# Modulated transformer layer with two FFNs, attention, convolution and final norm

A Trainium2 kernel in Tile, and a series of changes to it. Each change is traced through the code, then its result is given.

The kernel runs one conditioned layer over 1024 tokens in two blocks, `L0` and `L1`, plus a 256-token context block `CX`: a first FFN, a mix of attention and a three-tap convolution, a second FFN and a final norm. Most matmul operands are split into a high and a low float32r part, and the products are summed in PSUM; the tensor engine multiplies and transposes, the scalar and vector engines evacuate, split and normalise, and the sync queue issues the DMAs. Attention runs 16 groups of 128 queries by four heads, and `back` for one group is interleaved with `soft` for the next. SBUF is reused through named one-slot tags such as `A2` and `X0a`, and PSUM through the tags `in`, `o` and `m` with 4, 3 and 1 buffers. A new tenant of a slot waits until every access to the earlier tenant is done, and the semaphores are generated from these dependencies.

## The inputs

The reference program's inputs, by name, type and shape:

~~~text
x: float32 [1, 1024, 1024]
c: float32 [1, 1024]
ctx: float32 [1, 256, 1024]
c_ctx: float32 [1024]
w_ada: float32 [1, 1024, 9216]
b_ada: float32 [1, 9216]
norm_ffn1: float32 [1, 1024]
w_ffn1_in: float32 [1, 1024, 5632]
w_ffn1_out: float32 [1, 2816, 1024]
norm_mix: float32 [1, 1024]
w_mix_in: float32 [1, 1024, 2304]
q_norm: float32 [1, 64]
k_norm: float32 [1, 64]
conv_w: float32 [1, 3, 512]
attn_out_norm: float32 [1, 512]
conv_out_norm: float32 [1, 512]
w_mix_out: float32 [1, 1024, 1024]
norm_ffn2: float32 [1, 1024]
w_ffn2_in: float32 [1, 1024, 5632]
w_ffn2_out: float32 [1, 2816, 1024]
final_norm: float32 [1024]
~~~

## The kernel

This version passes the check below.

~~~python
from contextlib import ExitStack
import concourse.bass as bass
from concourse import mybir
from concourse._compat import with_exitstack
F32 = mybir.dt.float32
F32R = mybir.dt.float32r
AF = mybir.ActivationFunctionType
ALU = mybir.AluOpType
AX = mybir.AxisListType
P = 128
D = 1024
KD = D // P
SEQ = 1024
CTX = 256
DFF = 2816
NF = DFF // P
HD = 64
EPS = 1e-6
SCALE = HD ** -0.5
NKEY = SEQ + CTX
NKT = NKEY // P
@with_exitstack
def layer_kernel(
    ctx: ExitStack,
    tc,
    x_d,
    c_d,
    ctx_d,
    cctx_d,
    wada_d,
    bada_d,
    nf1_d,
    wi1_d,
    wo1_d,
    nmix_d,
    wmi_d,
    qn_d,
    kn_d,
    conv_d,
    an_d,
    cn_d,
    wmo_d,
    nf2_d,
    wi2_d,
    wo2_d,
    fin_d,
    const_d,
    rope_d,
    out_d,
):
    nc = tc.nc
    pe, act, dve, sp = nc.tensor, nc.scalar, nc.vector, nc.sync
    base = ctx.enter_context(tc.tile_pool(name="base", bufs=1))
    wp = ctx.enter_context(tc.tile_pool(name="wp", bufs=1))
    tp = ctx.enter_context(tc.tile_pool(name="tp", bufs=1))
    def slot(tag, shape, dt, name):
        return base.tile(shape, dt, tag=tag, name=name)
    def t2(name, shape=None, dt=F32):
        return tp.tile(shape or [P, 512], dt, tag="t2", name=name, bufs=6)
    cst = base.tile([P, 148], F32, name="cst")
    sp.dma_start(cst, const_d)
    ident = cst[:, 0:128]
    ones1 = cst[:, 128:129]
    blk2 = cst[:, 130:132]
    epst = base.tile([P, 1], F32, name="epst")
    dve.memset(epst, EPS)
    oh = base.tile([P, 4, 4], F32R, name="oh")
    ohf = cst[:, 132:148].rearrange("p (a b) -> p a b", a=4)
    act.copy(oh, ohf)
    rows = tp.tile([P, P], F32, tag="t2", name="rows", bufs=6)
    crow = tp.tile([16, P], F32, tag="t2", name="crow", bufs=6)
    sp.dma_start(crow[0:8, :], c_d.rearrange("o (a b) -> (o a) b", b=P))
    sp.dma_start(crow[8:16, :], cctx_d.rearrange("(a b) -> a b", b=P))
    dve.memset(rows, 0.0)
    r0 = 0
    off = {}
    for nm, ap, n in (
        ("b", bada_d, 72), ("nf1", nf1_d, 8), ("nmix", nmix_d, 8), ("nf2", nf2_d, 8),
        ("fin", fin_d, 8), ("an", an_d, 4), ("cn", cn_d, 4),
    ):
        src = ap.rearrange("o (a b) -> (o a) b", b=P) if nm != "fin" else ap.rearrange("(a b) -> a b", b=P)
        sp.dma_start(rows[r0:r0 + n, :], src)
        off[nm] = r0
        r0 += n
    sp.dma_start(rows[r0:r0 + 12, :], conv_d.rearrange("t (a b) -> (t a) b", b=P))
    off["cw"] = r0
    r0 += 12
    for nm, ap in (("qn", qn_d), ("kn", kn_d)):
        sp.dma_start(rows[r0:r0 + 1, 0:64], ap)
        sp.dma_start(rows[r0:r0 + 1, 64:128], ap)
        off[nm] = r0
        r0 += 1
    cols = base.tile([P, P], F32, name="cols")
    cs = base.tile([P, 2, 8], F32, name="cs")
    mod = base.tile([P, 2, 9, 8], F32, name="mod")
    amod = base.tile([P, 2, 3, 8], F32, name="amod")
    qgain = base.tile([P, 1], F32, name="qgain")
    def col(nm, i=0, n=1):
        return cols[:, off[nm] + i:off[nm] + i + n]
    xs_d = [tc.dram_tile([P, KD, 512], F32, name=f"xs{b}") for b in range(2)]
    psum = ctx.enter_context(tc.tile_pool(name="ps", bufs=1, space=bass.MemoryType.PSUM))
    psbufs = {"in": 4, "o": 3, "m": 1}
    def ps(tag, shape, name):
        return psum.tile(shape, F32, tag=tag, name=name, bufs=psbufs[tag])
    pt0 = ps("m", [P, 16], "pt0")
    pe.transpose(pt0, crow[0:16, :], ident[0:16, 0:16])
    act.activation(cs.rearrange("p a b -> p (a b)"), pt0, AF.Silu)
    pt1 = ps("m", [P, P], "pt1")
    pe.transpose(pt1, rows, ident)
    dve.tensor_copy(cols, pt1)
    dve.tensor_scalar(qgain, col("qn"), SCALE, None, op0=ALU.mult)
    def raw(name):
        return wp.tile([P, 1024], F32, tag="raw", name=name, bufs=3)
    def finish_mod(j, ms):
        for m in ms:
            if m in (1, 4, 7):
                i = (1, 4, 7).index(m)
                nm = ("nf1", "nmix", "nf2")[i]
                dve.scalar_tensor_tensor(amod[:, j, i, :], mod[:, j, m, :], 1.0, col(nm, 0, 8),
                                         op0=ALU.add, op1=ALU.mult)
            if m in (2, 8):
                dve.tensor_scalar(mod[:, j, m, :], mod[:, j, m, :], 0.5, None, op0=ALU.mult)
    def ada_head_steps():
        pm = [ps("in", [2, 512], f"pm{i}") for i in range(4)]
        for k in range(KD):
            for m in range(2):
                w = raw("wa")
                sp.dma_start(w, wada_d[k * P:(k + 1) * P, m * D:(m + 1) * D])
                for hh in range(2):
                    pe.matmul(pm[2 * m + hh], cs[:, :, k], w[:, hh * 512:(hh + 1) * 512],
                              start=(k == 0), stop=(k == KD - 1))
            yield
        mrow = slot("A3", [2, 4, 512], F32, "mrow")
        for i in range(4):
            act.copy(mrow[:, i, :], pm[i])
        pc = ps("m", [P, 2, 8, 2], "pc")
        for m in range(2):
            for d in range(8):
                pe.transpose(pc[:, m, d, :], mrow[:, 2 * m + d // 4, (d % 4) * P:(d % 4 + 1) * P],
                             ident[0:2, 0:2])
        for j in range(2):
            dve.tensor_tensor(mod[:, j, 0:2, :], pc[:, :, :, j],
                              col("b", 0, 16).rearrange("p (m d) -> p m d", m=2), op=ALU.add)
            finish_mod(j, (0, 1))
        yield
    def ada_steps(pairs):
        n = len(pairs)
        acc = slot("A2", [P, n, 1024], F32, "acc")
        for m in sorted(set(m for _, m in pairs)):
            idx = [i for i, (_, mm) in enumerate(pairs) if mm == m]
            for k in range(KD):
                w = raw("wa")
                sp.dma_start(w, wada_d[k * P:(k + 1) * P, m * D:(m + 1) * D])
                for i in idx:
                    j = pairs[i][0]
                    if k == 0:
                        dve.tensor_scalar(acc[:, i, :], w, cs[:, j, k:k + 1], None, op0=ALU.mult)
                    else:
                        dve.scalar_tensor_tensor(acc[:, i, :], w, cs[:, j, k:k + 1], acc[:, i, :],
                                                 op0=ALU.mult, op1=ALU.add)
                yield
        rowt = slot("A3", [n, 2, 512], F32, "rowt")
        for hh in range(2):
            pr = ps("m", [n, 512], "pr")
            for i in range(n):
                hi = t2("ahi", dt=F32R)
                lo = t2("alo", dt=F32R)
                a = acc[:, i, hh * 512:(hh + 1) * 512]
                act.copy(hi, a)
                dve.tensor_tensor(lo, a, hi.bitcast(F32), op=ALU.subtract)
                pe.matmul(pr, oh[:, i, 0:n], hi, start=(i == 0), stop=False)
                pe.matmul(pr, oh[:, i, 0:n], lo, start=False, stop=(i == n - 1))
            act.copy(rowt[:, hh, :], pr)
            yield
        pc = ps("m", [P, 8, n], "pc2")
        for d in range(8):
            pe.transpose(pc[:, d, :], rowt[:, d // 4, (d % 4) * P:(d % 4 + 1) * P], ident[0:n, 0:n])
        for i, (j, m) in enumerate(pairs):
            dve.tensor_tensor(mod[:, j, m, :], pc[:, :, i], col("b", 8 * m, 8), op=ALU.add)
        for i, (j, m) in enumerate(pairs):
            finish_mod(j, (m,))
        yield
    class Blk:
        pass
    def mkblk(name, N, j, t0, xtags, htags):
        b = Blk()
        b.name, b.N, b.j, b.t0, b.htags = name, N, j, t0, htags
        if len(xtags) == 2:
            b.x = [slot(t, [P, 4, N], F32, f"x_{name}") for t in xtags]
        else:
            t = slot(xtags[0], [P, 8, N], F32, f"x_{name}")
            b.x = [t[:, 0:4, :], t[:, 4:8, :]]
        return b
    def xd(b, d):
        return b.x[d // 4][:, d % 4, :]
    def load_x(b, src):
        for t in range(b.N // P):
            xt = tp.tile([P, 1024], F32, tag="hh", name="xtok", bufs=2)
            sp.dma_start(xt, src[t * P:(t + 1) * P, :])
            for half in range(2):
                pt = ps("o", [P, 4, P], "ptx")
                for d in range(4):
                    pe.transpose(pt[:, d, :], xt[:, (half * 4 + d) * P:(half * 4 + d + 1) * P], ident)
                act.copy(b.x[half][:, :, t * P:(t + 1) * P], pt)
            yield
    def rstd_bcast(s, N, nfeat, name):
        nt = N // P
        ss = ps("m", [P, nt], "ss")
        for t in range(nt):
            pe.matmul(ss[:, t:t + 1], s[:, t * P:(t + 1) * P], ones1, start=True, stop=True)
        sd = tp.tile([P, nt], F32, tag="sd", name="sd", bufs=2)
        act.activation(sd, ss, AF.Sqrt, scale=1.0 / nfeat, bias=epst)
        rs = tp.tile([P, nt], F32, tag="rs", name="rs", bufs=2)
        dve.reciprocal(rs, sd)
        rb = ps("m", [P, N], "rb")
        for t in range(nt):
            pe.matmul(rb[:, t * P:(t + 1) * P], rs[:, t:t + 1].to_broadcast([P, P]), ident,
                      start=True, stop=True)
        r = tp.tile([P, N], F32, tag="rbs", name="rbs", bufs=1)
        act.copy(r, rb)
        return r
    def sumsq(chunks, N):
        s = t2("ssum", [P, N])
        act.activation(s, chunks[0], AF.Square)
        for ch in chunks[1:]:
            q = t2("sq", [P, N])
            act.activation(q, ch, AF.Square)
            dve.tensor_tensor(s, s, q, op=ALU.add)
        return s
    def split_h(b, dt_name):
        hi = slot(b.htags[0], [P, KD, b.N], F32R, f"h{b.name}h")
        lo = slot(b.htags[1], [P, KD, b.N], F32R, f"h{b.name}l")
        return hi, lo
    def norm_mod_steps(b, which):
        N = b.N
        s = t2("ssum", [P, N])
        act.activation(s, xd(b, 0), AF.Square)
        for d in range(1, KD):
            q = t2("sq", [P, N])
            act.activation(q, xd(b, d), AF.Square)
            dve.tensor_tensor(s, s, q, op=ALU.add)
            if d % 2 == 1:
                yield
        r = rstd_bcast(s, N, D, b.name)
        yield
        hi, lo = split_h(b, "h")
        sh = (0, 3, 6)[which]
        for d in range(KD):
            t = t2("nt", [P, N])
            dve.scalar_tensor_tensor(t, xd(b, d), amod[:, b.j, which, d:d + 1], r,
                                     op0=ALU.mult, op1=ALU.mult)
            bias = mod[:, b.j, sh, d:d + 1]
            act.activation(hi[:, d, :], t, AF.Identity, bias=bias)
            dve.scalar_tensor_tensor(lo[:, d, :], t, bias, hi[:, d, :].bitcast(F32),
                                     op0=ALU.add, op1=ALU.subtract)
            if d % 2 == 1:
                yield
        b.h = (hi, lo)
        yield
    def norm_mod(b, which):
        for _ in norm_mod_steps(b, which):
            pass
    def wunit(src, shape3, name):
        r = raw("wr")
        rv = r.rearrange("p (a b) -> p a b", a=shape3) if shape3 else r
        sp.dma_start(rv, src)
        w = wp.tile([P, 2, 1024], F32R, tag="wu", name=name, bufs=5)
        act.copy(w[:, 0, :], r)
        dve.tensor_tensor(w[:, 1, :], r, w[:, 0, :].bitcast(F32), op=ALU.subtract)
        return w
    def wcols(w_d, c0, name):
        return wunit(w_d[:, c0:c0 + P].rearrange("(k p) c -> p k c", p=P), KD, name)
    def wrows(w_d, r0, name):
        return wunit(w_d[r0:r0 + P, :], None, name)
    def proj(pt, w, b):
        hi, lo = b.h
        for k in range(KD):
            wh = w[:, 0, k * P:(k + 1) * P]
            wl = w[:, 1, k * P:(k + 1) * P]
            pe.matmul(pt, wh, hi[:, k, :], start=(k == 0), stop=False)
            pe.matmul(pt, wh, lo[:, k, :], start=False, stop=False)
            pe.matmul(pt, wl, hi[:, k, :], start=False, stop=(k == KD - 1))
    class FFN:
        def __init__(self, blocks, wi, wo, gm):
            self.blocks, self.wi, self.wo, self.gm = blocks, wi, wo, gm
            self.T = sum(b.N for b in blocks)
            self.offs = {}
            o = 0
            for b in blocks:
                self.offs[b.name] = o
                o += b.N
            self.st = [dict() for _ in range(NF)]
        def load(self, f):
            st = self.st[f]
            if "g" not in st:
                st["g"] = wcols(self.wi, f * P, "wg")
                st["u"] = wcols(self.wi, DFF + f * P, "wu_")
        def load_o(self, f):
            self.st[f]["o"] = wrows(self.wo, f * P, "wo")
        def gate(self, f, b):
            st = self.st[f]
            if "hh" not in st:
                st["hh"] = tp.tile([P, 2, self.T], F32R, tag="hh", name="hh", bufs=2)
            st["pg" + b.name] = ps("in", [P, b.N], "pg")
            proj(st["pg" + b.name], st["g"], b)
        def up(self, f, b):
            st = self.st[f]
            pu = ps("in", [P, b.N], "pu")
            proj(pu, st["u"], b)
            hh, o = st["hh"], self.offs[b.name]
            sg = t2("sg", [P, b.N])
            act.activation(sg, st["pg" + b.name], AF.Silu)
            dve.tensor_tensor(sg, sg, pu, op=ALU.mult)
            act.copy(hh[:, 0, o:o + b.N], sg)
            dve.tensor_tensor(hh[:, 1, o:o + b.N], sg, hh[:, 0, o:o + b.N].bitcast(F32), op=ALU.subtract)
        def out(self, f, b, d, c0=0, n=None):
            st = self.st[f]
            n = n or b.N
            w, hh, o = st["o"], st["hh"], self.offs[b.name] + c0
            po = ps("o", [P, n], "po")
            wh = w[:, 0, d * P:(d + 1) * P]
            wl = w[:, 1, d * P:(d + 1) * P]
            pe.matmul(po, wh, hh[:, 0, o:o + n], start=True, stop=False)
            pe.matmul(po, wh, hh[:, 1, o:o + n], start=False, stop=False)
            pe.matmul(po, wl, hh[:, 0, o:o + n], start=False, stop=True)
            xv = xd(b, d)[:, c0:c0 + n]
            dve.scalar_tensor_tensor(xv, po, mod[:, b.j, self.gm, d:d + 1], xv, op0=ALU.mult, op1=ALU.add)
        def run(self, side=None, first_split=False, tail=None):
            blocks = self.blocks
            for f in range(NF):
                self.load(f)
                if f == 0 and first_split:
                    self.load(1)
                    for b in blocks:
                        for ff in range(2):
                            self.gate(ff, b)
                            self.up(ff, b)
                    groups = []
                elif f == 1 and first_split:
                    groups = []
                elif f == NF - 1 and tail is not None:
                    tail(f)
                    return
                else:
                    groups = [(k, b) for b in blocks for k in (self.gate, self.up)]
                chunks = [(b, d) for b in blocks for d in range(KD)] if f > 0 else []
                ng = max(len(groups), 1)
                per = -(-len(chunks) // ng)
                for i in range(ng):
                    if groups:
                        groups[i][0](f, groups[i][1])
                    for b, d in chunks[i * per:(i + 1) * per]:
                        self.out(f - 1, b, d)
                self.load_o(f)
                if side is not None:
                    side(f)
            for b in blocks:
                for d in range(KD):
                    self.out(NF - 1, b, d)
    def adv(gen, n=1):
        for _ in range(n):
            if next(gen, "end") == "end":
                return False
        return True
    L0 = mkblk("0", 512, 0, 0, ("X0a", "X0b"), ("A0", "A1"))
    L1 = mkblk("1", 512, 0, 512, ("X1a", "X1b"), ("A2", "A3"))
    CX = mkblk("c", 256, 1, 1024, ("XCa", "XCb"), ("HC0", "HC1"))
    gx0 = load_x(L0, x_d[0:512])
    gxc = load_x(CX, ctx_d)
    ga = ada_head_steps()
    for k in range(KD):
        adv(ga)
        if k < 4:
            adv(gx0)
    adv(gx0, 9)
    adv(ga, 9)
    norm_mod(L0, 0)
    adv(gxc, 9)
    norm_mod(CX, 0)
    gens = [
        ada_steps([(0, 2), (1, 2)]),
        load_x(L1, x_d[512:1024]),
        ada_steps([(0, 3), (0, 4), (1, 3), (1, 4)]),
        ada_steps([(0, 5), (0, 6), (0, 7), (0, 8)]),
    ]
    def side_a(f):
        n = 11 if f == 0 else 3
        for _ in range(n):
            while gens and not adv(gens[0]):
                gens.pop(0)
        if f == NF - 1:
            while gens:
                if not adv(gens[0]):
                    gens.pop(0)
            norm_mod(L1, 0)
    FFN([L0, CX], wi1_d, wo1_d, 2).run(side_a, first_split=True)
    kst_cc = []
    v_c = base.tile([P, 2, 2, P], F32R, name="v_c")
    def qk_raw(pt, N, gain, dst, ss):
        act.activation(dst, pt, AF.Identity, scale=gain)
        sq = t2("qsq", [P, N])
        act.activation(sq, pt, AF.Square)
        for t in range(N // P):
            pe.matmul(ss[:, t, :], sq[:, t * P:(t + 1) * P], blk2, start=True, stop=True)
    def qk_rs(ss, nt, name):
        n = nt * 2
        sd = tp.tile([P, 32], F32, tag="sd", name=name + "sd", bufs=2)
        act.activation(sd[:, 0:n], ss.rearrange("p a b -> p (a b)"), AF.Sqrt, scale=1.0 / HD, bias=epst)
        rs = tp.tile([P, 32], F32, tag="rs", name=name + "rs", bufs=2)
        dve.reciprocal(rs[:, 0:n], sd[:, 0:n])
        return rs[:, 0:n].rearrange("p (a b) -> p a b", b=2)
    def qk_scale(g, N, rs, tabs, dst):
        nt = N // P
        rx = t2("rx", [P, nt, 2, HD])
        dve.tensor_copy(rx, rs.unsqueeze(3).to_broadcast([P, nt, 2, HD]))
        rb = ps("o", [P, N], "qrb")
        for t in range(nt):
            pe.matmul(rb[:, t * P:(t + 1) * P], rx[:, t].rearrange("p a b -> p (a b)"), ident,
                      start=True, stop=True)
        if tabs is not None:
            ct, st = tabs
            sw = t2("qsw", [P, N])
            gp = g.rearrange("(a b) n -> a b n", b=2)
            wp_ = sw.rearrange("(a b) n -> a b n", b=2)
            sp.dma_start(wp_[:, 0, :], gp[:, 1, :])
            sp.dma_start(wp_[:, 1, :], gp[:, 0, :])
            dve.tensor_tensor(g, g, ct, op=ALU.mult)
            dve.tensor_tensor(sw, sw, st, op=ALU.mult)
            dve.tensor_tensor(g, g, sw, op=ALU.add)
        dve.tensor_tensor(dst, g, rb, op=ALU.mult)
    def expand_k(kf, kst, c0, N):
        for g in range(2):
            src = kf[g * HD:(g + 1) * HD, :]
            hi0 = kst[g][g * HD:(g + 1) * HD, 0, c0:c0 + N]
            for r in range(2):
                act.copy(kst[g][r * HD:(r + 1) * HD, 0, c0:c0 + N], src)
            for r in range(2):
                dve.tensor_tensor(kst[g][r * HD:(r + 1) * HD, 1, c0:c0 + N], src, hi0.bitcast(F32),
                                  op=ALU.subtract)
    def make_v(pt, N, vt, t0):
        vf = t2("vf", [P, N])
        act.copy(vf, pt)
        nt = N // P
        pv = ps("o", [P, nt, P], "pvt")
        for t in range(nt):
            pe.transpose(pv[:, t, :], vf[:, t * P:(t + 1) * P], ident)
        for g in range(2):
            src = pv[:, :, g * HD:(g + 1) * HD]
            hi = vt[:, t0:t0 + nt, g, 0:HD]
            act.copy(hi, src)
            dve.tensor_tensor(vt[:, t0:t0 + nt, g, HD:P], src, hi.bitcast(F32), op=ALU.subtract)
    def ctx_kv():
        kt_ = slot("XCb", [P, 2, 2, CTX], F32R, "kstc")
        kst_cc.extend([kt_[:, 0], kt_[:, 1]])
        kst_c = kst_cc
        w = wcols(wmi_d, 512, "wk")
        pt = ps("in", [P, CTX], "pk")
        proj(pt, w, CX)
        kf = t2("kfc", [P, CTX])
        ss = ps("m", [P, 2, 2], "kss")
        qk_raw(pt, CTX, col("kn"), kf, ss)
        qk_scale(kf, CTX, qk_rs(ss, 2, "kc"), None, kf)
        expand_k(kf, kst_c, 0, CTX)
        w = wcols(wmi_d, 640, "wv")
        pt = ps("in", [P, CTX], "pv")
        proj(pt, w, CX)
        make_v(pt, CTX, v_c, 0)
    def spill(b, i):
        for h in range(2):
            sp.dma_start(xs_d[i][:, 4 * h:4 * h + 4, :], b.x[h])
    gens_b = [norm_mod_steps(CX, 1), norm_mod_steps(L0, 1)]
    kv_done = []
    def side_b(f):
        if f >= 1:
            for _ in range(2):
                if gens_b and not adv(gens_b[0]):
                    gens_b.pop(0)
                    if len(gens_b) == 1:
                        ctx_kv()
                    else:
                        spill(L0, 0)
    FFN([L1], wi1_d, wo1_d, 2).run(side_b)
    assert not gens_b
    norm_mod(L1, 1)
    spill(L1, 1)
    cu = [slot(f"HC{i}", [P, 2, SEQ + 2], F32, f"cu{i}") for i in range(2)]
    for i in range(2):
        dve.memset(cu[i][:, :, 0:1], 0.0)
        dve.memset(cu[i][:, :, SEQ + 1:SEQ + 2], 0.0)
    sT = [None, None]
    def cu_proj(b, j):
        w = wcols(wmi_d, 1280 + j * P, "wc")
        pc = ps("in", [P, 512], "pcc")
        proj(pc, w, b)
        ct = t2("cgate")
        act.copy(ct, pc)
        w = wcols(wmi_d, 1792 + j * P, "wuu")
        pu = ps("in", [P, 512], "puu")
        proj(pu, w, b)
        dve.tensor_tensor(cu[j // 2][:, j % 2, 1 + b.t0:1 + b.t0 + 512], ct, pu, op=ALU.mult)
    def b_proj(b, j):
        w = wcols(wmi_d, 768 + j * P, "wb")
        pb = ps("in", [P, 512], "pbb")
        proj(pb, w, b)
        return pb
    def conv_do(i, j, dst):
        t0 = 512 * i
        z = cu[j // 2][:, j % 2, :]
        dve.tensor_scalar(dst, z[:, t0:t0 + 512], col("cw", j), None, op0=ALU.mult)
        dve.scalar_tensor_tensor(dst, z[:, t0 + 1:t0 + 513], col("cw", 4 + j), dst,
                                 op0=ALU.mult, op1=ALU.add)
        dve.scalar_tensor_tensor(dst, z[:, t0 + 2:t0 + 514], col("cw", 8 + j), dst,
                                 op0=ALU.mult, op1=ALU.add)
    tabs = {}
    def btabs(i):
        if i not in tabs:
            tabs[i] = slot("XCa", [P, 2, 512], F32, "tabs")
            sp.dma_start(tabs[i], rope_d[:, :, 512 * i:512 * i + 512])
        return tabs[i][:, 0, :], tabs[i][:, 1, :]
    def k_proj(b, i, dst):
        w = wcols(wmi_d, 512, "wk")
        pt = ps("in", [P, 512], "pk")
        proj(pt, w, b)
        ss = ps("m", [P, 4, 2], "kss")
        qk_raw(pt, 512, col("kn"), dst, ss)
        qk_scale(dst, 512, qk_rs(ss, 4, "k"), btabs(i), dst)
    def v_proj(b, i, vt):
        w = wcols(wmi_d, 640, "wv")
        pt = ps("in", [P, 512], "pv")
        proj(pt, w, b)
        make_v(pt, 512, vt, 4 * i)
    def q_proj(b, i, qf):
        ss = ps("m", [P, 16, 2], "qss")
        for t in range(4):
            w = wcols(wmi_d, t * P, "wq")
            pt = ps("in", [P, 512], "pq")
            proj(pt, w, b)
            qk_raw(pt, 512, qgain, qf[:, t, :], ss[:, 4 * t:4 * t + 4, :])
        return qk_rs(ss, 16, "q")
    def q_rope(i, qf, rs, t):
        qk_scale(qf[:, t, :], 512, rs[:, 4 * t:4 * t + 4, :], btabs(i), qf[:, t, :])
    def expand_q(qf, qst, t):
        e, o = qst[:, 2 * t, :], qst[:, 2 * t + 1, :]
        act.copy(e[0:64, :], qf[0:64, :])
        act.copy(o[64:128, :], qf[64:128, :])
        dve.tensor_tensor(e[64:128, :], qf[0:64, :], e[0:64, :].bitcast(F32), op=ALU.subtract)
        dve.tensor_tensor(o[0:64, :], qf[64:128, :], o[64:128, :].bitcast(F32), op=ALU.subtract)
    sT[0] = tp.tile([P, 4, 512], F32, tag="hh", name="sT0", bufs=2)
    for j in range(4):
        cu_proj(L0, j)
        act.copy(sT[0][:, j, :], b_proj(L0, j))
    q0 = slot("X0a", [P, 4, 512], F32, "q0")
    rs0 = q_proj(L0, 0, q0)
    k0 = slot("X1b", [P, 512], F32, "k0")
    v_l = slot("X1a", [P, 8, 2, P], F32R, "v_l")
    k_proj(L0, 0, k0)
    v_proj(L0, 0, v_l)
    qst = [slot(f"A{i}", [P, 8, 512], F32R, f"qst{i}") for i in range(2)]
    sT[1] = tp.tile([P, 4, 512], F32, tag="hh", name="sT1", bufs=2)
    for j in range(4):
        q_rope(0, q0, rs0, j)
        cu_proj(L1, j)
        expand_q(q0[:, j, :], qst[0], j)
        t = t2("cv")
        conv_do(0, j, t)
        dve.tensor_tensor(sT[0][:, j, :], sT[0][:, j, :], t, op=ALU.mult)
        conv_do(1, j, sT[1][:, j, :])
    q1 = slot("X0b", [P, 4, 512], F32, "q1")
    rs1 = q_proj(L1, 1, q1)
    k1 = t2("k1")
    k_proj(L1, 1, k1)
    kst = [slot(f"HC{g}", [P, 2, SEQ], F32R, f"kst{g}") for g in range(2)]
    expand_k(k0, kst, 0, 512)
    expand_k(k1, kst, 512, 512)
    v_proj(L1, 1, v_l)
    for j in range(4):
        pb = b_proj(L1, j)
        dve.tensor_tensor(sT[1][:, j, :], sT[1][:, j, :], pb, op=ALU.mult)
        if j < 3:
            q_rope(1, q1, rs1, j)
            expand_q(q1[:, j, :], qst[1], j)
    aT = [slot(f"X0{'ab'[i]}", [P, 4, 512], F32, f"aT{i}") for i in range(2)]
    KTS = ((0, 1, 2), (3, 4), (5, 6, 7), (8, 9))
    def soft(qt, g, h, pdst, rsum):
        i, qc = qt // 4, (qt % 4) * P
        q = qst[i][:, 4 * g + h, qc:qc + P]
        mx = tp.tile([P, 3], F32, tag="mx", name="mx", bufs=4)
        sp_ = []
        for c in range(3):
            n = 512 if c < 2 else CTX
            t = ps("in", [P, n], "s_")
            sp_.append(t)
            for r in range(2):
                ks = kst[g][:, r, c * 512:(c + 1) * 512] if c < 2 else kst_cc[g][:, r, :]
                pe.matmul(t, q, ks, start=(r == 0), stop=(r == 1))
            dve.tensor_reduce(mx[:, c:c + 1], t, axis=AX.X, op=ALU.max)
        nm = tp.tile([P, 1], F32, tag="nm", name="nm", bufs=4)
        dve.tensor_reduce(nm, mx, axis=AX.X, op=ALU.max, negate=True)
        for c in range(3):
            n = 512 if c < 2 else CTX
            act.activation(pdst[:, c * 512:c * 512 + n], sp_[c], AF.Exp, bias=nm,
                           accum_out=rsum[:, h, c:c + 1])
    def tp_t(ptiles, kt):
        pt = ps("o", [P, 4, P], "pT")
        for h in range(4):
            pe.transpose(pt[:, h, :], ptiles[h][:, kt * P:(kt + 1) * P], ident)
        hi = t2("pth", dt=F32R)
        lo = t2("ptl", dt=F32R)
        ptf = pt.rearrange("p a b -> p (a b)")
        act.copy(hi, ptf)
        dve.tensor_tensor(lo, ptf, hi.bitcast(F32), op=ALU.subtract)
        return hi, lo
    def tp_v(g, pv, kt, hl):
        v = v_l[:, kt, g, :] if kt < 8 else v_c[:, kt - 8, g, :]
        pe.matmul(pv, v, hl[0], start=(kt == 0), stop=False)
        pe.matmul(pv, v, hl[1], start=False, stop=(kt == NKT - 1))
    def attn_end(qt, g, pv, rsum):
        i, qc = qt // 4, (qt % 4) * P
        rt = tp.tile([P, 4], F32, tag="rt", name="rt", bufs=2)
        dve.tensor_reduce(rt, rsum, axis=AX.X, op=ALU.add)
        rr = tp.tile([P, 4], F32, tag="rr", name="rr", bufs=2)
        dve.reciprocal(rr, rt)
        rx = t2("rx", [P, 4, HD])
        act.copy(rx, rr.unsqueeze(2).to_broadcast([P, 4, HD]))
        rbp = ps("o", [P, 2, P], "rbp")
        for e in range(2):
            pe.matmul(rbp[:, e, :], rx[:, 2 * e:2 * e + 2].rearrange("p a b -> p (a b)"), ident,
                      start=True, stop=True)
        tm = t2("atm", [HD, 4, P])
        pvv = pv.rearrange("p (a b) -> p a b", a=4)
        act.copy(tm, pvv[HD:P])
        dst = aT[i][:, 2 * g:2 * g + 2, qc:qc + P]
        for e in range(2):
            dve.tensor_tensor(dst[e * HD:(e + 1) * HD], pvv[0:HD, e::2, :], tm[:, e::2, :], op=ALU.add)
        dve.tensor_tensor(dst, dst, rbp, op=ALU.mult)
    def back(prev, kts):
        qt, g, ptiles, rsum, st = prev
        if "pv" not in st:
            st["pv"] = ps("m", [P, 512], "pvo")
        for kt in kts:
            hl = tp_t(ptiles, kt)
            if "pend" in st:
                tp_v(g, st["pv"], *st["pend"])
            st["pend"] = (kt, hl)
        if kts[-1] == NKT - 1:
            tp_v(g, st["pv"], *st["pend"])
            attn_end(qt, g, st["pv"], rsum)
    prev = None
    for gi in range(16):
        qt, g = gi // 2, gi % 2
        big = slot(("A2", "A3")[gi % 2], [P, 3, 1280], F32, "pbig")
        sm = wp.tile([P, 1280], F32, tag="wu", name="psm", bufs=5)
        ptiles = [big[:, 0, :], big[:, 1, :], big[:, 2, :], sm]
        rsum = tp.tile([P, 4, 3], F32, tag="rsum", name="rsum", bufs=3)
        for h in range(4):
            soft(qt, g, h, ptiles[h], rsum)
            if gi == 0 and h == 0:
                q_rope(1, q1, rs1, 3)
                expand_q(q1[:, 3, :], qst[1], 3)
            if prev is not None:
                back(prev, KTS[h])
        prev = (qt, g, ptiles, rsum, {})
    for h in range(4):
        back(prev, KTS[h])
    def mix_norm(i, tags):
        hi = slot(tags[0], [P, KD, 512], F32R, f"mh{i}")
        lo = slot(tags[1], [P, KD, 512], F32R, f"ml{i}")
        for src, o, nm in ((aT[i], 0, "an"), (sT[i], 4, "cn")):
            s = sumsq([src[:, j, :] for j in range(4)], 512)
            r = rstd_bcast(s, 512, 512, "m")
            for j in range(4):
                t = t2("mt")
                dve.scalar_tensor_tensor(t, src[:, j, :], col(nm, j), r, op0=ALU.mult, op1=ALU.mult)
                act.copy(hi[:, o + j, :], t)
                dve.tensor_tensor(lo[:, o + j, :], t, hi[:, o + j, :].bitcast(F32), op=ALU.subtract)
        return hi, lo
    def reload(b, i, tags):
        b.x = [slot(t, [P, 4, 512], F32, f"x_{b.name}") for t in tags]
        for h in range(2):
            sp.dma_start(b.x[h], xs_d[i][:, 4 * h:4 * h + 4, :])
    def mix_out(b):
        for d in range(KD):
            w = wcols(wmo_d, d * P, "wmo")
            po = ps("o", [P, 512], "pmo")
            proj(po, w, b)
            dve.scalar_tensor_tensor(xd(b, d), po, mod[:, 0, 5, d:d + 1], xd(b, d),
                                     op0=ALU.mult, op1=ALU.add)
    reload(L0, 0, ("X1a", "X1b"))
    L0.h = mix_norm(0, ("A2", "A3"))
    L1.h = mix_norm(1, ("A0", "A1"))
    reload(L1, 1, ("X0a", "X0b"))
    F2 = FFN([L0, L1], wi2_d, wo2_d, 8)
    mix_out(L0)
    L0.htags = ("A2", "A3")
    L1.htags = ("A0", "A1")
    mix_out(L1)
    F2.load(0)
    norm_mod(L0, 2)
    norm_mod(L1, 2)
    dg = slot("XCa", [P, KD, P], F32, "dg")
    for d in range(KD):
        act.activation(dg[:, d, :], ident, AF.Copy, scale=col("fin", d))
    def final(b, c0, n):
        nt = n // P
        s = sumsq([xd(b, d)[:, c0:c0 + n] for d in range(KD)], n)
        ss = ps("m", [P, nt], "fss")
        for t in range(nt):
            pe.matmul(ss[:, t:t + 1], s[:, t * P:(t + 1) * P], ones1, start=True, stop=True)
        sd = tp.tile([P, nt], F32, tag="sd", name="fsd", bufs=2)
        act.activation(sd, ss, AF.Sqrt, scale=1.0 / D, bias=epst)
        rs = tp.tile([P, nt], F32, tag="rs", name="frs", bufs=2)
        dve.reciprocal(rs, sd)
        for t in range(nt):
            ot = wp.tile([P, 1024], F32, tag="wu", name="ot", bufs=5)
            c = c0 + t * P
            for half in range(2):
                pt = ps("in", [P, 4, P], "pto")
                for d in range(4):
                    pe.matmul(pt[:, d, :], b.x[half][:, d, c:c + P], dg[:, 4 * half + d, :],
                              start=True, stop=True)
                o = ot[:, half * 512:(half + 1) * 512]
                pf = pt.rearrange("p a b -> p (a b)")
                if half == 0:
                    act.activation(o, pf, AF.Copy, scale=rs[:, t:t + 1])
                else:
                    dve.tensor_scalar(o, pf, rs[:, t:t + 1], None, op0=ALU.mult)
            sp.dma_start(out_d[b.t0 + c:b.t0 + c + P, :], ot)
    def tail(f):
        F2.gate(f, L0)
        F2.up(f, L0)
        F2.load_o(f)
        for d in range(KD):
            F2.out(f - 1, L0, d)
        F2.gate(f, L1)
        for d in range(KD):
            F2.out(f, L0, d)
        F2.up(f, L1)
        final(L0, 0, 512)
        for d in range(KD):
            F2.out(f - 1, L1, d)
        for c0 in (0, 256):
            for d in range(KD):
                F2.out(f, L1, d, c0, 256)
            final(L1, c0, 256)
    F2.run(None, first_split=True, tail=tail)
_INS = ['x', 'c', 'ctx', 'c_ctx', 'w_ada', 'b_ada', 'norm_ffn1', 'w_ffn1_in', 'w_ffn1_out', 'norm_mix',
        'w_mix_in', 'q_norm', 'k_norm', 'conv_w', 'attn_out_norm', 'conv_out_norm', 'w_mix_out',
        'norm_ffn2', 'w_ffn2_in', 'w_ffn2_out', 'final_norm']
_SQUEEZE = {'x', 'ctx', 'w_ada', 'w_ffn1_in', 'w_ffn1_out', 'w_mix_in', 'conv_w', 'w_mix_out',
            'w_ffn2_in', 'w_ffn2_out'}
def _constants():
    import numpy as np
    cst = np.zeros((P, 148), np.float32)
    cst[:, 0:128] = np.eye(P, dtype=np.float32)
    cst[:, 128] = 1.0
    cst[0:64, 130] = 1.0
    cst[64:128, 131] = 1.0
    for i in range(4):
        cst[:, 132 + 4 * i + i] = 1.0
    n_freq = HD // 4
    inv = (np.float32(10000.0) ** (-np.arange(n_freq, dtype=np.float32) / np.float32(n_freq))).astype(np.float32)
    t = np.arange(SEQ)
    row = (t // 64).astype(np.float32)
    colu = (t % 64).astype(np.float32)
    ang = np.concatenate([row[:, None] * inv, colu[:, None] * inv], axis=-1)
    cos, sin = np.cos(ang), np.sin(ang)
    rope = np.zeros((P, 2, SEQ), np.float32)
    for p in range(P):
        i = (p % HD) // 2
        rope[p, 0] = cos[:, i]
        rope[p, 1] = sin[:, i] if p % 2 else -sin[:, i]
    return cst, rope
def _build(arrays):
    import numpy as np
    import concourse.bacc as bacc
    import concourse.tile as tile
    nc = bacc.Bacc("TRN2", target_bir_lowering=False, num_devices=1)
    args = [nc.dram_tensor(n, a.shape, mybir.dt.from_np(a.dtype), kind="ExternalInput").ap()
            for n, a in arrays.items()]
    out = nc.dram_tensor("out_0_dram", (SEQ, D), F32, kind="ExternalOutput").ap()
    with tile.TileContext(nc) as tc:
        layer_kernel(tc, *args, out)
    return nc
def _arrays(inputs):
    import numpy as np
    arrays = {}
    for name in _INS:
        a = np.ascontiguousarray(np.asarray(inputs[name]))
        if name in _SQUEEZE:
            a = a.reshape(a.shape[1:])
        arrays[f"in_{name}_dram"] = a
    cst, rope = _constants()
    arrays["in_const_dram"] = cst
    arrays["in_rope_dram"] = rope
    return arrays
def kernel(**inputs):
    from concourse.bass_utils import run_bass_kernel_spmd as run
    arrays = _arrays(inputs)
    nc = _build(arrays)
    r = run(nc, [arrays], core_ids=[0])
    return r.results[0]["out_0_dram"].reshape(1, SEQ, D)
~~~

## The check

Each version is built for the chip and then run in the instruction-level simulator with its race detector on. The run must end, and the outputs must be finite and agree with the reference within bounds. A version can fail by a data race (a PSUM bank conflict among them), a semaphore race, a deadlock, NaN or inf, wrong values, a read of memory that it has not written, or a refusal by the build. The simulator fills memory that was never written with NaN and refuses most reads of bytes that still belong to an earlier tile. Tile gives a tile its slot at its first write; tiles of one tag take their slots in the order in which the code first writes them, while other ready work may be reordered; a deadlock over slots is found when the kernel is built.

## Change 1, to the kernel above

~~~diff
--- before.py
+++ after.py
@@ -99,7 +99,7 @@
         return cols[:, off[nm] + i:off[nm] + i + n]
     xs_d = [tc.dram_tile([P, KD, 512], F32, name=f"xs{b}") for b in range(2)]
     psum = ctx.enter_context(tc.tile_pool(name="ps", bufs=1, space=bass.MemoryType.PSUM))
-    psbufs = {"in": 4, "o": 3, "m": 1}
+    psbufs = {"in": 3, "o": 4, "m": 1}
     def ps(tag, shape, name):
         return psum.tile(shape, F32, tag=tag, name=name, bufs=psbufs[tag])
     pt0 = ps("m", [P, 16], "pt0")
@@ -573,13 +573,16 @@
     expand_k(k0, kst, 0, 512)
     expand_k(k1, kst, 512, 512)
     v_proj(L1, 1, v_l)
-    for j in range(4):
+    def b1(j):
         pb = b_proj(L1, j)
         dve.tensor_tensor(sT[1][:, j, :], sT[1][:, j, :], pb, op=ALU.mult)
-        if j < 3:
-            q_rope(1, q1, rs1, j)
-            expand_q(q1[:, j, :], qst[1], j)
-    aT = [slot(f"X0{'ab'[i]}", [P, 4, 512], F32, f"aT{i}") for i in range(2)]
+    def q1_rope(j):
+        q_rope(1, q1, rs1, j)
+        expand_q(q1[:, j, :], qst[1], j)
+    b1(0)
+    q1_rope(0)
+    aT = [None, None]
+    POOLK = ()
     KTS = ((0, 1, 2), (3, 4), (5, 6, 7), (8, 9))
     def soft(qt, g, h, pdst, rsum):
         i, qc = qt // 4, (qt % 4) * P
@@ -607,6 +610,12 @@
         hi = t2("pth", dt=F32R)
         lo = t2("ptl", dt=F32R)
         ptf = pt.rearrange("p a b -> p (a b)")
+        if kt in POOLK:
+            pf = wp.tile([P, 512], F32, tag="raw", name="ptf", bufs=3)
+            act.copy(pf, ptf)
+            nc.gpsimd.tensor_scalar(hi, pf, 1.0, 0.0, op0=ALU.mult, op1=ALU.add)
+            nc.gpsimd.tensor_tensor(lo, pf, hi.bitcast(F32), op=ALU.subtract)
+            return hi, lo
         act.copy(hi, ptf)
         dve.tensor_tensor(lo, ptf, hi.bitcast(F32), op=ALU.subtract)
         return hi, lo
@@ -629,6 +638,8 @@
         tm = t2("atm", [HD, 4, P])
         pvv = pv.rearrange("p (a b) -> p a b", a=4)
         act.copy(tm, pvv[HD:P])
+        if aT[i] is None:
+            aT[i] = slot(("X0a", "X0b")[i], [P, 4, 512], F32, f"aT{i}")
         dst = aT[i][:, 2 * g:2 * g + 2, qc:qc + P]
         for e in range(2):
             dve.tensor_tensor(dst[e * HD:(e + 1) * HD], pvv[0:HD, e::2, :], tm[:, e::2, :], op=ALU.add)
@@ -645,27 +656,10 @@
         if kts[-1] == NKT - 1:
             tp_v(g, st["pv"], *st["pend"])
             attn_end(qt, g, st["pv"], rsum)
-    prev = None
-    for gi in range(16):
-        qt, g = gi // 2, gi % 2
-        big = slot(("A2", "A3")[gi % 2], [P, 3, 1280], F32, "pbig")
-        sm = wp.tile([P, 1280], F32, tag="wu", name="psm", bufs=5)
-        ptiles = [big[:, 0, :], big[:, 1, :], big[:, 2, :], sm]
-        rsum = tp.tile([P, 4, 3], F32, tag="rsum", name="rsum", bufs=3)
-        for h in range(4):
-            soft(qt, g, h, ptiles[h], rsum)
-            if gi == 0 and h == 0:
-                q_rope(1, q1, rs1, 3)
-                expand_q(q1[:, 3, :], qst[1], 3)
-            if prev is not None:
-                back(prev, KTS[h])
-        prev = (qt, g, ptiles, rsum, {})
-    for h in range(4):
-        back(prev, KTS[h])
     def mix_norm(i, tags):
         hi = slot(tags[0], [P, KD, 512], F32R, f"mh{i}")
         lo = slot(tags[1], [P, KD, 512], F32R, f"ml{i}")
-        for src, o, nm in ((aT[i], 0, "an"), (sT[i], 4, "cn")):
+        for src, o, nm in ((sT[i], 4, "cn"), (aT[i], 0, "an")):
             s = sumsq([src[:, j, :] for j in range(4)], 512)
             r = rstd_bcast(s, 512, 512, "m")
             for j in range(4):
@@ -678,24 +672,48 @@
         b.x = [slot(t, [P, 4, 512], F32, f"x_{b.name}") for t in tags]
         for h in range(2):
             sp.dma_start(b.x[h], xs_d[i][:, 4 * h:4 * h + 4, :])
-    def mix_out(b):
-        for d in range(KD):
-            w = wcols(wmo_d, d * P, "wmo")
-            po = ps("o", [P, 512], "pmo")
-            proj(po, w, b)
-            dve.scalar_tensor_tensor(xd(b, d), po, mod[:, 0, 5, d:d + 1], xd(b, d),
-                                     op0=ALU.mult, op1=ALU.add)
-    reload(L0, 0, ("X1a", "X1b"))
-    L0.h = mix_norm(0, ("A2", "A3"))
-    L1.h = mix_norm(1, ("A0", "A1"))
-    reload(L1, 1, ("X0a", "X0b"))
+    def mix_out(b, d):
+        w = wcols(wmo_d, d * P, "wmo")
+        po = ps("in", [P, 512], "pmo")
+        proj(po, w, b)
+        dve.scalar_tensor_tensor(xd(b, d), po, mod[:, 0, 5, d:d + 1], xd(b, d),
+                                 op0=ALU.mult, op1=ALU.add)
+    prev = None
+    for gi in range(16):
+        qt, g = gi // 2, gi % 2
+        sm = wp.tile([P, 1280], F32, tag="wu", name="psm", bufs=5)
+        if gi == 0:
+            ptiles = [slot("X0a", [P, 1280], F32, "p0"), slot("X1b", [P, 1280], F32, "p1"), sm,
+                      wp.tile([P, 1280], F32, tag="wu", name="psm", bufs=5)]
+        else:
+            big = slot(("A2", "A3")[gi % 2], [P, 3, 1280], F32, "pbig")
+            ptiles = [big[:, 0, :], big[:, 1, :], big[:, 2, :], sm]
+        rsum = tp.tile([P, 4, 3], F32, tag="rsum", name="rsum", bufs=3)
+        for h in range(4):
+            soft(qt, g, h, ptiles[h], rsum)
+            if gi == 0 and h < 3:
+                b1(h + 1)
+                q1_rope(h + 1)
+            if prev is not None:
+                back(prev, KTS[h])
+        prev = (qt, g, ptiles, rsum, {})
+    for h in range(4):
+        back(prev, KTS[h])
+    L0.h = mix_norm(0, ("A0", "A2"))
+    reload(L0, 0, ("X1b", "X0a"))
+    for d in range(KD):
+        mix_out(L0, d)
+    L1.h = mix_norm(1, ("A1", "A3"))
+    reload(L1, 1, ("X1a", "X0b"))
     F2 = FFN([L0, L1], wi2_d, wo2_d, 8)
-    mix_out(L0)
-    L0.htags = ("A2", "A3")
-    L1.htags = ("A0", "A1")
-    mix_out(L1)
+    L0.htags = ("A0", "A2")
+    L1.htags = ("A1", "A3")
+    gn = norm_mod_steps(L0, 2)
+    for d in range(KD):
+        mix_out(L1, d)
+        adv(gn, 2)
     F2.load(0)
-    norm_mod(L0, 2)
+    adv(gn, 99)
     norm_mod(L1, 2)
     dg = slot("XCa", [P, KD, P], F32, "dg")
     for d in range(KD):
~~~

The change gives PSUM tag `in` three buffers and `o` four, moves `b1` and `q1_rope` for chunks 1–3 into the first attention group, stores that group's probabilities elsewhere, allocates `aT` lazily and reorders the mix phase. Two things are to be checked: whether `p0` and `p1` take `X0a` and `X1b` only after earlier tenants' last reads, and whether every set of simultaneously live `in` tiles fits its buffers.

`p0` takes `X0a` after `q0`, whose last read is `expand_q(q0[:, j, :], qst[0], j)` at `j` = 3, above the attention loop. `p1` takes `X1b` after `k0`, last read by `expand_k(k0, kst, 0, 512)`. `aT[0]` follows `p0` and is first written in `attn_end`, after the `kt` = 9 transposes that read `p0`. These tenancies hold.

`ada_head_steps` asks for four `pm` tiles, while `"in": 3` gives three slots. At `k` = 0, `pm[0]`, `pm[1]` and `pm[2]` take them, and `pm[3]` waits. A slot is freed only after `act.copy(mrow[:, i, :], pm[i])`, which needs the `k` = 7 matmul.

Each `m` = 1 tile `wa` feeds `pm[3]`, so it keeps its `raw` slot. With the other matmuls pulled ahead, the `m` = 1 tiles of `k` = 0, 1 and 2 fill all three `raw` slots, and the first tile of `k` = 3 gets none. `pm[0]` therefore never reaches `k` = 7, no copy runs, and `pm[3]` never gets a slot: a deadlock.

Verdict: it deadlocks.

Result: the version deadlocked.

~~~text
DeadlockException: Deadlock detected!
Tile pm3_115 (needed by I-123, InstMatmult from kernel.py::130) is waiting for a slot of tag 'in' of pool 'ps' (bufs=3); all of that tag's slots are held by pm0_112, pm1_113, pm2_114.
Tile wa_182 (needed by I-183, InstDMACopy from kernel.py::128) is waiting for a slot of tag 'raw' of pool 'wp' (bufs=3); all of that tag's slots are held by wa_120, wa_142, wa_164.
Tile tabs_8804 (needed by I-8805, InstDMACopy from kernel.py::518) is waiting for a slot of tag 'XCa' of pool 'base' (bufs=1); all of that tag's slots are held by x_c_110.
If the tiles on a line above must be live at the same time, raise bufs= for their tag or give some of them another tag.
  line 817, in kernel: nc = _build(arrays)
  line 799, in _build: with tile.TileContext(nc) as tc:
~~~

## Change 2, to the kernel above

~~~diff
--- before.py
+++ after.py
@@ -573,12 +573,14 @@
     expand_k(k0, kst, 0, 512)
     expand_k(k1, kst, 512, 512)
     v_proj(L1, 1, v_l)
-    for j in range(4):
+    def b1(j):
         pb = b_proj(L1, j)
         dve.tensor_tensor(sT[1][:, j, :], sT[1][:, j, :], pb, op=ALU.mult)
-        if j < 3:
-            q_rope(1, q1, rs1, j)
-            expand_q(q1[:, j, :], qst[1], j)
+    def q1_rope(j):
+        q_rope(1, q1, rs1, j)
+        expand_q(q1[:, j, :], qst[1], j)
+    b1(0)
+    q1_rope(0)
     aT = [slot(f"X0{'ab'[i]}", [P, 4, 512], F32, f"aT{i}") for i in range(2)]
     KTS = ((0, 1, 2), (3, 4), (5, 6, 7), (8, 9))
     def soft(qt, g, h, pdst, rsum):
@@ -645,27 +647,10 @@
         if kts[-1] == NKT - 1:
             tp_v(g, st["pv"], *st["pend"])
             attn_end(qt, g, st["pv"], rsum)
-    prev = None
-    for gi in range(16):
-        qt, g = gi // 2, gi % 2
-        big = slot(("A2", "A3")[gi % 2], [P, 3, 1280], F32, "pbig")
-        sm = wp.tile([P, 1280], F32, tag="wu", name="psm", bufs=5)
-        ptiles = [big[:, 0, :], big[:, 1, :], big[:, 2, :], sm]
-        rsum = tp.tile([P, 4, 3], F32, tag="rsum", name="rsum", bufs=3)
-        for h in range(4):
-            soft(qt, g, h, ptiles[h], rsum)
-            if gi == 0 and h == 0:
-                q_rope(1, q1, rs1, 3)
-                expand_q(q1[:, 3, :], qst[1], 3)
-            if prev is not None:
-                back(prev, KTS[h])
-        prev = (qt, g, ptiles, rsum, {})
-    for h in range(4):
-        back(prev, KTS[h])
     def mix_norm(i, tags):
         hi = slot(tags[0], [P, KD, 512], F32R, f"mh{i}")
         lo = slot(tags[1], [P, KD, 512], F32R, f"ml{i}")
-        for src, o, nm in ((aT[i], 0, "an"), (sT[i], 4, "cn")):
+        for src, o, nm in ((sT[i], 4, "cn"), (aT[i], 0, "an")):
             s = sumsq([src[:, j, :] for j in range(4)], 512)
             r = rstd_bcast(s, 512, 512, "m")
             for j in range(4):
@@ -678,24 +663,44 @@
         b.x = [slot(t, [P, 4, 512], F32, f"x_{b.name}") for t in tags]
         for h in range(2):
             sp.dma_start(b.x[h], xs_d[i][:, 4 * h:4 * h + 4, :])
-    def mix_out(b):
-        for d in range(KD):
-            w = wcols(wmo_d, d * P, "wmo")
-            po = ps("o", [P, 512], "pmo")
-            proj(po, w, b)
-            dve.scalar_tensor_tensor(xd(b, d), po, mod[:, 0, 5, d:d + 1], xd(b, d),
-                                     op0=ALU.mult, op1=ALU.add)
-    reload(L0, 0, ("X1a", "X1b"))
-    L0.h = mix_norm(0, ("A2", "A3"))
-    L1.h = mix_norm(1, ("A0", "A1"))
-    reload(L1, 1, ("X0a", "X0b"))
+    def mix_out(b, d):
+        w = wcols(wmo_d, d * P, "wmo")
+        po = ps("in", [P, 512], "pmo")
+        proj(po, w, b)
+        dve.scalar_tensor_tensor(xd(b, d), po, mod[:, 0, 5, d:d + 1], xd(b, d),
+                                 op0=ALU.mult, op1=ALU.add)
+    prev = None
+    for gi in range(16):
+        qt, g = gi // 2, gi % 2
+        big = slot(("A2", "A3")[gi % 2], [P, 3, 1280], F32, "pbig")
+        sm = wp.tile([P, 1280], F32, tag="wu", name="psm", bufs=5)
+        ptiles = [big[:, 0, :], big[:, 1, :], big[:, 2, :], sm]
+        rsum = tp.tile([P, 4, 3], F32, tag="rsum", name="rsum", bufs=3)
+        for h in range(4):
+            soft(qt, g, h, ptiles[h], rsum)
+            if gi == 0 and h < 3:
+                b1(h + 1)
+                q1_rope(h + 1)
+            if prev is not None:
+                back(prev, KTS[h])
+        prev = (qt, g, ptiles, rsum, {})
+    L0.h = mix_norm(0, ("A0", "A2"))
+    reload(L0, 0, ("X1b", "X0a"))
+    for h in range(4):
+        back(prev, KTS[h])
+        mix_out(L0, 2 * h)
+        mix_out(L0, 2 * h + 1)
+    L1.h = mix_norm(1, ("A1", "A3"))
+    reload(L1, 1, ("X1a", "X0b"))
     F2 = FFN([L0, L1], wi2_d, wo2_d, 8)
-    mix_out(L0)
-    L0.htags = ("A2", "A3")
-    L1.htags = ("A0", "A1")
-    mix_out(L1)
+    L0.htags = ("A0", "A2")
+    L1.htags = ("A1", "A3")
+    gn = norm_mod_steps(L0, 2)
+    for d in range(KD):
+        mix_out(L1, d)
+        adv(gn, 2)
     F2.load(0)
-    norm_mod(L0, 2)
+    adv(gn, 99)
     norm_mod(L1, 2)
     dg = slot("XCa", [P, KD, P], F32, "dg")
     for d in range(KD):
~~~

The change moves `b1` and `q1_rope` for chunks 1–3 into the first attention group and starts L0's `mix_norm`, `reload` and `mix_out` around the last group's `back` calls. Two things are to be checked: whether the first `pbig` can take `A2` given where `b1` still reads `L1.h`, and whether `aT[0]` is complete when `mix_norm(0, ("A0", "A2"))` reads it.

`b1(j)` calls `b_proj(L1, j)`, whose `proj` reads `hi` of `L1.h` in `A2`, a one-slot tag. The last such read is `b1(h + 1)` at `h` = 2 of group 0. Yet `soft` at `h` = 0 must write its `AF.Exp` into `big[:, 0, :]`, and `big` also needs `A2`. Its three `s_` tiles wait for that `Exp` and hold three of four `in` slots.

`b1(1)` passes through the fourth slot, since the multiply into `sT[1]` frees its `pb`. `soft` at `h` = 1 then puts its `c` = 0 scores there; their `Exp` also goes to `big`, and `c` = 1 finds no slot. The `pb` of `b1(2)` stands behind those scores in the tag's order. So `b1(2)` and `b1(3)` never run, `A2` stays held, and no `Exp` frees a score tile.

`attn_end` uses `i = qt // 4`, so groups 0 to 7 complete `aT[0]`, the last during group 8. The final `back` calls have `qt` = 7 and write `aT[1]`. That place holds; the circle over `A2` and `in` deadlocks the build.

Verdict: it deadlocks.

Result: the version deadlocked.

~~~text
DeadlockException: Deadlock detected!
Tile x_1_13318 (needed by I-13320, InstDMACopy from kernel.py::665) is waiting for a slot of tag 'X1a' of pool 'base' (bufs=1); all of that tag's slots are held by v_l_8761.
Tile wr_13004 (needed by I-13005, InstDMACopy from kernel.py::266) is waiting for a slot of tag 'raw' of pool 'wp' (bufs=3); all of that tag's slots are held by wr_12889, wr_12920, wr_12973.
Tile pbig_9543 (needed by I-9561, InstActivation from kernel.py::603) is waiting for a slot of tag 'A2' of pool 'base' (bufs=1); all of that tag's slots are held by h1h_8187.
Tile s__9618 (needed by I-9619, InstMatmult from kernel.py::597) is waiting for a slot of tag 'in' of pool 'ps' (bufs=4); all of that tag's slots are held by s__9547, s__9551, s__9555, s__9614.
[cut]
~~~

## Change 3, to the kernel above

~~~diff
--- before.py
+++ after.py
@@ -573,12 +573,14 @@
     expand_k(k0, kst, 0, 512)
     expand_k(k1, kst, 512, 512)
     v_proj(L1, 1, v_l)
-    for j in range(4):
+    def b1(j):
         pb = b_proj(L1, j)
         dve.tensor_tensor(sT[1][:, j, :], sT[1][:, j, :], pb, op=ALU.mult)
-        if j < 3:
-            q_rope(1, q1, rs1, j)
-            expand_q(q1[:, j, :], qst[1], j)
+    def q1_rope(j):
+        q_rope(1, q1, rs1, j)
+        expand_q(q1[:, j, :], qst[1], j)
+    b1(0)
+    q1_rope(0)
     aT = [slot(f"X0{'ab'[i]}", [P, 4, 512], F32, f"aT{i}") for i in range(2)]
     KTS = ((0, 1, 2), (3, 4), (5, 6, 7), (8, 9))
     def soft(qt, g, h, pdst, rsum):
@@ -629,6 +631,8 @@
         tm = t2("atm", [HD, 4, P])
         pvv = pv.rearrange("p (a b) -> p a b", a=4)
         act.copy(tm, pvv[HD:P])
+        if aT[i] is None:
+            aT[i] = slot(("X0a", "X0b")[i], [P, 4, 512], F32, f"aT{i}")
         dst = aT[i][:, 2 * g:2 * g + 2, qc:qc + P]
         for e in range(2):
             dve.tensor_tensor(dst[e * HD:(e + 1) * HD], pvv[0:HD, e::2, :], tm[:, e::2, :], op=ALU.add)
@@ -645,27 +649,10 @@
         if kts[-1] == NKT - 1:
             tp_v(g, st["pv"], *st["pend"])
             attn_end(qt, g, st["pv"], rsum)
-    prev = None
-    for gi in range(16):
-        qt, g = gi // 2, gi % 2
-        big = slot(("A2", "A3")[gi % 2], [P, 3, 1280], F32, "pbig")
-        sm = wp.tile([P, 1280], F32, tag="wu", name="psm", bufs=5)
-        ptiles = [big[:, 0, :], big[:, 1, :], big[:, 2, :], sm]
-        rsum = tp.tile([P, 4, 3], F32, tag="rsum", name="rsum", bufs=3)
-        for h in range(4):
-            soft(qt, g, h, ptiles[h], rsum)
-            if gi == 0 and h == 0:
-                q_rope(1, q1, rs1, 3)
-                expand_q(q1[:, 3, :], qst[1], 3)
-            if prev is not None:
-                back(prev, KTS[h])
-        prev = (qt, g, ptiles, rsum, {})
-    for h in range(4):
-        back(prev, KTS[h])
     def mix_norm(i, tags):
         hi = slot(tags[0], [P, KD, 512], F32R, f"mh{i}")
         lo = slot(tags[1], [P, KD, 512], F32R, f"ml{i}")
-        for src, o, nm in ((aT[i], 0, "an"), (sT[i], 4, "cn")):
+        for src, o, nm in ((sT[i], 4, "cn"), (aT[i], 0, "an")):
             s = sumsq([src[:, j, :] for j in range(4)], 512)
             r = rstd_bcast(s, 512, 512, "m")
             for j in range(4):
@@ -678,24 +665,44 @@
         b.x = [slot(t, [P, 4, 512], F32, f"x_{b.name}") for t in tags]
         for h in range(2):
             sp.dma_start(b.x[h], xs_d[i][:, 4 * h:4 * h + 4, :])
-    def mix_out(b):
-        for d in range(KD):
-            w = wcols(wmo_d, d * P, "wmo")
-            po = ps("o", [P, 512], "pmo")
-            proj(po, w, b)
-            dve.scalar_tensor_tensor(xd(b, d), po, mod[:, 0, 5, d:d + 1], xd(b, d),
-                                     op0=ALU.mult, op1=ALU.add)
-    reload(L0, 0, ("X1a", "X1b"))
-    L0.h = mix_norm(0, ("A2", "A3"))
-    L1.h = mix_norm(1, ("A0", "A1"))
-    reload(L1, 1, ("X0a", "X0b"))
+    def mix_out(b, d):
+        w = wcols(wmo_d, d * P, "wmo")
+        po = ps("in", [P, 512], "pmo")
+        proj(po, w, b)
+        dve.scalar_tensor_tensor(xd(b, d), po, mod[:, 0, 5, d:d + 1], xd(b, d),
+                                 op0=ALU.mult, op1=ALU.add)
+    prev = None
+    for gi in range(16):
+        qt, g = gi // 2, gi % 2
+        big = slot(("A2", "A3")[gi % 2], [P, 3, 1280], F32, "pbig")
+        sm = wp.tile([P, 1280], F32, tag="wu", name="psm", bufs=5)
+        ptiles = [big[:, 0, :], big[:, 1, :], big[:, 2, :], sm]
+        rsum = tp.tile([P, 4, 3], F32, tag="rsum", name="rsum", bufs=3)
+        for h in range(4):
+            soft(qt, g, h, ptiles[h], rsum)
+            if gi == 0 and h < 3:
+                b1(h + 1)
+                q1_rope(h + 1)
+            if prev is not None:
+                back(prev, KTS[h])
+        prev = (qt, g, ptiles, rsum, {})
+    L0.h = mix_norm(0, ("A0", "A2"))
+    reload(L0, 0, ("X1b", "X0a"))
+    for h in range(4):
+        back(prev, KTS[h])
+        mix_out(L0, 2 * h)
+        mix_out(L0, 2 * h + 1)
+    L1.h = mix_norm(1, ("A1", "A3"))
+    reload(L1, 1, ("X1a", "X0b"))
     F2 = FFN([L0, L1], wi2_d, wo2_d, 8)
-    mix_out(L0)
-    L0.htags = ("A2", "A3")
-    L1.htags = ("A0", "A1")
-    mix_out(L1)
+    L0.htags = ("A0", "A2")
+    L1.htags = ("A1", "A3")
+    gn = norm_mod_steps(L0, 2)
+    for d in range(KD):
+        mix_out(L1, d)
+        adv(gn, 2)
     F2.load(0)
-    norm_mod(L0, 2)
+    adv(gn, 99)
     norm_mod(L1, 2)
     dg = slot("XCa", [P, KD, P], F32, "dg")
     for d in range(KD):
~~~

The change spreads `b1` and `q1_rope` over the first attention group, adds an `aT[i] is None` guard in `attn_end`, and interleaves L0's `mix_out` with the last group's `back`. Two things are to be checked: whether `mh0`, `ml0` and the reloaded `x_0` take slots that the last `back` calls no longer need, and whether `L1.h` in `A2` is fully read before `pbig` must take that slot.

The last `back` calls serve group 15 with `qt` = 7: they read its `big` in `A3`, its `sm`, `v_l` in `X1a` and `v_c`, and write `aT[1]` in `X0b`. `mh0` takes `A0`, whose `qst[0]` `soft` reads only for `qt` below 4. `ml0` takes `A2` after group 14's `big`, read by `back` during group 15. `x_0` takes `X1b`, past `k0`, and `X0a`, whose `aT[0]` `mix_norm` has just read. These slots are free. The guard `if aT[i] is None:` never fires, because the list is filled at once.

`hi` of `L1.h` holds `A2` until `b1(3)`, called after `soft` at `h` = 2 of group 0. `soft` at `h` = 0 must already write `Exp` into `big` in `A2`, so its three `s_` tiles keep three of four `in` slots. `b1(1)` uses the fourth and frees it; the `h` = 1 scores for `c` = 0 take it, and `c` = 1 waits. `b1(2)` needs an `in` slot after those scores, so it and `b1(3)` never run, `A2` is never freed, and the build deadlocks.

Verdict: it deadlocks.

Result: the version deadlocked.

~~~text
DeadlockException: Deadlock detected!
Tile x_1_13318 (needed by I-13320, InstDMACopy from kernel.py::667) is waiting for a slot of tag 'X1a' of pool 'base' (bufs=1); all of that tag's slots are held by v_l_8761.
Tile wr_13004 (needed by I-13005, InstDMACopy from kernel.py::266) is waiting for a slot of tag 'raw' of pool 'wp' (bufs=3); all of that tag's slots are held by wr_12889, wr_12920, wr_12973.
Tile pbig_9543 (needed by I-9561, InstActivation from kernel.py::603) is waiting for a slot of tag 'A2' of pool 'base' (bufs=1); all of that tag's slots are held by h1h_8187.
Tile s__9618 (needed by I-9619, InstMatmult from kernel.py::597) is waiting for a slot of tag 'in' of pool 'ps' (bufs=4); all of that tag's slots are held by s__9547, s__9551, s__9555, s__9614.
[cut]
~~~

## Change 4, to the kernel above

~~~diff
--- before.py
+++ after.py
@@ -573,13 +573,15 @@
     expand_k(k0, kst, 0, 512)
     expand_k(k1, kst, 512, 512)
     v_proj(L1, 1, v_l)
-    for j in range(4):
+    def b1(j):
         pb = b_proj(L1, j)
         dve.tensor_tensor(sT[1][:, j, :], sT[1][:, j, :], pb, op=ALU.mult)
-        if j < 3:
-            q_rope(1, q1, rs1, j)
-            expand_q(q1[:, j, :], qst[1], j)
-    aT = [slot(f"X0{'ab'[i]}", [P, 4, 512], F32, f"aT{i}") for i in range(2)]
+    def q1_rope(j):
+        q_rope(1, q1, rs1, j)
+        expand_q(q1[:, j, :], qst[1], j)
+    b1(0)
+    q1_rope(0)
+    aT = [None, None]
     KTS = ((0, 1, 2), (3, 4), (5, 6, 7), (8, 9))
     def soft(qt, g, h, pdst, rsum):
         i, qc = qt // 4, (qt % 4) * P
@@ -629,6 +631,8 @@
         tm = t2("atm", [HD, 4, P])
         pvv = pv.rearrange("p (a b) -> p a b", a=4)
         act.copy(tm, pvv[HD:P])
+        if aT[i] is None:
+            aT[i] = slot(("X0a", "X0b")[i], [P, 4, 512], F32, f"aT{i}")
         dst = aT[i][:, 2 * g:2 * g + 2, qc:qc + P]
         for e in range(2):
             dve.tensor_tensor(dst[e * HD:(e + 1) * HD], pvv[0:HD, e::2, :], tm[:, e::2, :], op=ALU.add)
~~~

The change replaces the four-pass loop before attention with functions `b1` and `q1_rope`, called there for chunk 0, and allocates each `aT[i]` at its first use in `attn_end`. Two things are to be checked: whether `aT[0]` and `aT[1]` exist and are fully written before `mix_norm` reads them, and whether all four chunks of `qst[1]` and `sT[1]` get their updates before use.

`attn_end` fills `aT[i]` under `if aT[i] is None:` with `i = qt // 4`, so `aT[0]` appears at `qt` = 0 and `aT[1]` at `qt` = 4. Each group writes two of four chunks over 128 of 512 columns, so eight groups fill one tile. `mix_norm` stands below all 16 groups. This place holds.

`expand_q(qf, qst, t)` writes indices `2 * t` and `2 * t + 1`. `q1_rope(0)` gives `qst[1]` indices 0 and 1, and the call left in the attention loop, `expand_q(q1[:, 3, :], qst[1], 3)`, gives 6 and 7. Indices 2 to 5 are never written. `qst[1]` sits in `A1`, which `lo` of `L0.h` held before with the same 8 × 512 × 4 = 16384 bytes per partition.

`soft` reads `qst[i][:, 4 * g + h, qc:qc + P]`. Group 8 has `qt` = 4 and `g` = 0, so at `h` = 2 it reads index 2, whose bytes still belong to that `lo`; a chip would score with stale data. A second fault, `sT[1]` chunks 1 to 3 lacking their `b_proj` factor, reaches only the later `mix_norm(1, ...)`.

Verdict: it reads memory that it has not written, or goes out of bounds.

Result: the version read memory that it had not written, or went out of bounds.

~~~text
RuntimeError: Attempt to read data for sbuf tensor qst1_8862 (id: 723) accessed memory that's potentially conflicting with
  - h0l_6741 (line 57, id: 537)
~~~
